# A change to a kernel

A Trainium2 kernel in raw Bass. Each change is traced through the code before it is run; then its result is given, and at the end why.

## The inputs

From the reference program:

~~~python
D_MODEL = 1024
BATCH = 1
SEQ = 256
DEPTH = 2
N_MIXERS = 3
BLOCK = 128
RMS_EPS = 1e-6
SWA_HEADS = 16
SWA_KV_HEADS = 2
SWA_HEAD_DIM = 64
SWA_WINDOW = 128
REL_BUCKETS = 32
REL_MAX_DIST = 128
SB_HEADS = 16
SB_HEAD_DIM = 64
MLA_HEADS = 16
MLA_NOPE_DIM = 64
MLA_ROPE_DIM = 32
MLA_V_DIM = 64
MLA_Q_RANK = 384
MLA_KV_RANK = 256
ROPE_THETA = 10000.0
FFN_DIM = 2816
N_EXPERTS = 8
TOP_K = 2
EXPERT_DIM = 3584
kernel_name = 'hybrid_swa_stickbreak_mla_moe_trunk'
_drawn_inputs = setup_inputs
def setup_inputs(seed: int = 0) -> dict:
    key = jax.random.key(seed)
    ks = jax.random.split(key, 24)
    f32 = jnp.float32
    nA, nB, nC = _n_layers_of(0), _n_layers_of(1), _n_layers_of(2)
    n_dense, n_moe = len(range(0, DEPTH, 2)), len(range(1, DEPTH, 2))
    def w(k, shape, fan_in):
        return jax.random.normal(k, shape, f32) * (fan_in ** -0.5)
    def gain(k, shape):
        return 1.0 + 0.02 * jax.random.normal(k, shape, f32)
    qkv_a = (SWA_HEADS + 2 * SWA_KV_HEADS) * SWA_HEAD_DIM
    mla_down = MLA_Q_RANK + MLA_KV_RANK + MLA_ROPE_DIM
    return {
        'x': jax.random.normal(ks[0], (BATCH, SEQ, D_MODEL), f32),
        'rel_bias': 0.5 * jax.random.normal(ks[1], (REL_BUCKETS, SWA_HEADS), f32),
        'attn_norm': gain(ks[2], (DEPTH, D_MODEL)),
        'ffn_norm': gain(ks[3], (DEPTH, D_MODEL)),
        'final_norm': gain(ks[4], (D_MODEL,)),
        'swa_w_qkv': w(ks[5], (nA, D_MODEL, qkv_a), D_MODEL),
        'swa_b_qkv': 0.02 * jax.random.normal(ks[6], (nA, qkv_a), f32),
        'swa_sinks': 0.5 * jax.random.normal(ks[7], (nA, SWA_HEADS), f32),
        'swa_w_o': w(ks[8], (nA, SWA_HEADS * SWA_HEAD_DIM, D_MODEL), SWA_HEADS * SWA_HEAD_DIM),
        'sb_w_qkv': w(ks[9], (nB, D_MODEL, 3 * SB_HEADS * SB_HEAD_DIM), D_MODEL),
        'sb_w_o': w(ks[10], (nB, SB_HEADS * SB_HEAD_DIM, D_MODEL), SB_HEADS * SB_HEAD_DIM),
        'mla_w_down': w(ks[11], (nC, D_MODEL, mla_down), D_MODEL),
        'mla_q_norm': gain(ks[12], (nC, MLA_Q_RANK)),
        'mla_w_uq': w(ks[13], (nC, MLA_Q_RANK, MLA_HEADS * (MLA_NOPE_DIM + MLA_ROPE_DIM)), MLA_Q_RANK),
        'mla_kv_norm': gain(ks[14], (nC, MLA_KV_RANK)),
        'mla_w_ukv': w(ks[15], (nC, MLA_KV_RANK, MLA_HEADS * (MLA_NOPE_DIM + MLA_V_DIM)), MLA_KV_RANK),
        'mla_w_o': w(ks[16], (nC, MLA_HEADS * MLA_V_DIM, D_MODEL), MLA_HEADS * MLA_V_DIM),
        'ffn_w_gate': w(ks[17], (n_dense, D_MODEL, FFN_DIM), D_MODEL),
        'ffn_w_up': w(ks[18], (n_dense, D_MODEL, FFN_DIM), D_MODEL),
        'ffn_w_down': w(ks[19], (n_dense, FFN_DIM, D_MODEL), FFN_DIM),
        'moe_router': w(ks[20], (n_moe, D_MODEL, N_EXPERTS), D_MODEL),
        'moe_w_gate': w(ks[21], (n_moe, N_EXPERTS, D_MODEL, EXPERT_DIM), D_MODEL),
        'moe_w_up': w(ks[22], (n_moe, N_EXPERTS, D_MODEL, EXPERT_DIM), D_MODEL),
        'moe_w_down': w(ks[23], (n_moe, N_EXPERTS, EXPERT_DIM, D_MODEL), EXPERT_DIM),
    }
def setup_inputs(seed=0):
    import zlib
    import numpy as np
    out = dict(_drawn_inputs(seed))
    spreads = {}
    factors = {'final_norm': 2.872, 'swa_sinks': 5.349}
    for name, (base, spread) in spreads.items():
        noise = np.random.default_rng([zlib.crc32(name.encode()), seed]).standard_normal(out[name].shape)
        drawn = base * np.exp(spread * noise) if base else spread * noise
        out[name] = __import__('jax').numpy.asarray(drawn.astype(out[name].dtype))
    for name, factor in factors.items():
        out[name] = (out[name] * factor).astype(out[name].dtype)
    return out
~~~

## The kernel

This version passes the check below. Parts that the changes do not touch are left out, as marked.

~~~python
from contextlib import ExitStack
import numpy as np
import concourse.bass as bass
from concourse import mybir
F32 = mybir.dt.float32
F32R = mybir.dt.float32r
I32 = mybir.dt.int32
U32 = mybir.dt.uint32
ALU = mybir.AluOpType
ACT = mybir.ActivationFunctionType
AX = mybir.AxisListType
P = 128
SEQ, D = 256, 1024
TB = SEQ // P
DT = D // P
HALF = 512
DH = D // HALF
# ... lines 18 to 21 left out
GROUP = 4
# ... lines 23 to 27 left out
QUAD = 32
GROUPS = P // QUAD
CHUNKS = 3
CAP = CHUNKS * QUAD
# ... lines 32 to 34 left out
SPAN_TILES = SPAN // P
OUT = D // GROUPS
SLOTS = 8
SLOT = EDIM
# ... lines 39 to 52 left out
HALF_T = DT // 2
# ... lines 54 to 63 left out
        kind, b = name[1:]
        return kind != "down" and b < FFN_BLOCKS - 1 and (kind, b) != ("gate", 0)
    return name in (("q1", 1), ("k1", 0), ("k1", 1))
def unit_ends():
    ends, at = [], {}
    def add(name, *keys):
# ... lines 70 to 74 left out
    for kind, b in block_order(FFN_BLOCKS):
# ... lines 76 to 113 left out
    for tb in range(TB):
# ... lines 115 to 132 left out
        self.at, self.fills, self.frees, self.next = {}, [0] * 8, [0] * 8, 0
    def use(self, key, bank=None, counted=True):
        if bank is None:
            bank = self.next
            self.next = (bank + 1) % 8
        self.at[key] = (bank, self.fills[bank], self.frees[bank])
        self.fills[bank] += 1
        self.frees[bank] += counted
LAST = H // GROUP - 1
def plan():
# ... lines 143 to 171 left out
    for tb, bank in enumerate((4, 5)):
        u.use(("wo0", 0, tb), bank)
    u.use(("oT0", 1), 6)
    for tb, bank in enumerate((2, 7)):
# ... lines 176 to 186 left out
        for kind in ("gate", "up"):
# ... lines 188 to 194 left out
    for tb in range(TB):
# ... lines 196 to 211 left out
        for tb in range(TB):
# ... lines 213 to 215 left out
    for dh in range(DH):
        for tb in range(TB):
            u.use(("wo1", dh, tb), (4, 5, 0, 1)[2 * dh + tb])
    transposed("xT", (2, 3, 6, 7))
    u.use("quad logits", 4)
    u.use("logits", 5)
    u.use("places", 0)
    u.use(("first gather", 0), 1)
    u.use(("first gather", 1), 5)
    u.use("first slots", 7)
    fills, frees = list(u.fills), list(u.frees)
    for kind in ("g", "u"):
        for b in range(2 * CHUNKS):
            u.use((kind, b), b)
        if kind == "g":
# ... lines 231 to 243 stand in the diff
    def __init__(self, engine, sem):
        self.engine, self.sem, self.n, self.i, self.each = engine, sem, 0, None, 0
    def mark(self, instruction):
        instruction.then_inc(self.sem, 1)
        self.n += 1
    def settle(self):
        self.engine.wait_ge(self.sem, self.n if self.i is None else self.i * self.each + self.n)
# ... lines 251 to 256 left out
def build(nc, a):
    ctx = ExitStack()
    with ctx:
        def sb(name, shape, dt=F32):
            return ctx.enter_context(nc.sbuf_tensor(name, shape, dt))
        def sem(name):
            return ctx.enter_context(nc.semaphore(name))
        unit_size = HALF_T * HALF
        raw_area = sb("raw_area", [P, RAW * unit_size])
        x = sb("x", [P, TB, D])
        h = sb("h", [P, TB, D])
        qT = sb("qT", [P, FT, SEQ])
        kv_area = sb("kv_area", [P, 4096])
# ... lines 270 to 277 left out
        gain_row = sb("gain_row", [P, D])
# ... lines 279 to 287 left out
        sumsq = sb("sumsq", [P, TB, DH])
# ... lines 289 to 301 left out
        crowd = sb("crowd", [P, 8])
        posm = sb("posm", [P, TB, E])
        comb = sb("comb", [P, TB, E])
        pcol = sb("pcol", [P, TB, 1])
        top = sb("top", [P, TB, E])
# ... lines 307 to 317 stand in the diff
        with nc.sbuf_tensor("split_area", [P, split_size + input_size + 6 * HALF], F32R) as split_area:
            pass
        late_area = sb("late_area", [P, split_size + input_size + 6 * HALF])
        def place_of(area, n):
            return area[:, n * unit_size:(n + 1) * unit_size].rearrange("p (t n) -> p t n", t=HALF_T)
# ... lines 323 to 325 left out
        inT = split_area[:, split_size:split_size + input_size].rearrange("p (a t s) -> p a t s", a=2, t=DT)
# ... lines 327 to 329 left out
        slots = [area[:, n * SLOT:(n + 1) * SLOT] for area in (raw_area, late_area) for n in range(SLOTS // 2)]
        first_rows = gain_row[0:2 * DT, HALF + SEQ:HALF + SEQ + P]
        minus_ones = early_area[:, 0:P]
        other_rows = early_area[0:OTHERS, P:2 * P]
        router = early_area[:, :].rearrange("p (t e) -> p t e", t=DT)
        ident = ident_tile[:, :]
        tri = consts[:, C_TRI:C_TRI + P]
        before = consts[:, C_BEFORE:C_BEFORE + P]
# ... lines 338 to 341 left out
        bias_mask = kv_area[:, :].rearrange("p (h k) -> p h k", h=H)
# ... lines 343 to 345 left out
        gains = [c for n in range(2) for c in (first_columns[:, n * DT:(n + 1) * DT],
# ... lines 347 to 357 left out
        kT = kv_area[:, 0:2048].rearrange("p (t s) -> p t s", t=FT)
        v_sb = kv_area[:, 2048:4096].rearrange("p (t s) -> p t s", t=TB)
# ... lines 360 to 372 left out
        act_up = work[:, 0:CHUNKS * SPAN].rearrange("p (c f) -> p c f", c=CHUNKS)
        w0 = CHUNKS * SPAN
        place = work[:, w0:w0 + TB * CAP].rearrange("p (t s) -> p t s", t=TB)
        w0 += TB * CAP
        x_gained = [work[:, w0 + n * HALF:w0 + (n + 1) * HALF] for n in range(TB)]
        w0 = (SLOTS // 2) * SLOT
        gathered = late_area[:, w0:w0 + DT * CAP].rearrange("p (t s) -> p t s", t=DT)
# ... lines 380 to 400 stand in the diff
        high_done = sem("high_done")
        low_done = sem("low_done")
        units_used = sem("units_used")
        minus_sinks_ready = sem("minus_sinks_ready")
        first_biases_ready = sem("first_biases_ready")
# ... lines 406 to 436 left out
        h_ready = sem("h_ready")
# ... lines 438 to 457 left out
        h_stored = sem("h_stored")
        weights_ready = sem("weights_ready")
        rows_gathered = sem("rows_gathered")
        slots_ready = sem("slots_ready")
        pool_steps = sem("pool_steps")
# ... lines 463 to 468 left out
        def begin(pe, key, i=None):
            b, _, n = USES[key]
            if looped(key):
                pe.wait_ge(psum_free[b], i * FREES[b] + n)
            elif n > 0:
                pe.wait_ge(psum_free[b], n)
            return bank[:, b, :]
        def filled(ins, key):
            ins.then_inc(psum_full[USES[key][0]], 1)
        def full(eng, key, i=None):
            b, n, _ = USES[key]
            eng.wait_ge(psum_full[b], i * FILLS[b] + (n + 1) if looped(key) else n + 1)
            return bank[:, b, :]
        def freed(ins, key):
            ins.then_inc(psum_free[USES[key][0]], 1)
        def taken(eng, key, i=None):
            b, _, n = USES[key]
            eng.wait_ge(psum_free[b], i * FREES[b] + (n + 1) if looped(key) else n + 1)
# ... lines 487 to 498 left out
        for kind in ("gate", "up"):
            for n in range(2):
                narrow[AT[("ffn", kind, FFN_BLOCKS - 1)] + n] = FFN - (FFN_BLOCKS - 1) * HALF
        def make_high(act, n):
# ... lines 503 to 507 left out
            nc.scalar.copy(high[n % SPLIT][:, :, 0:c], raw[r][:, :, 0:c]).then_inc(high_done, 1)
        def make_high_halves(act, n):
            r, c = n % RAW, narrow.get(n, HALF)
            act.wait_ge(raw_full[r], 16)
            for part, signal in ((0, half_high), (1, high_done)):
                tiles = slice(part * HALF_T // 2, (part + 1) * HALF_T // 2)
                nc.scalar.copy(high[n % SPLIT][:, tiles, 0:c], raw[r][:, tiles, 0:c]).then_inc(signal, 1)
        def make_low_halves(dve, n, halves):
            r, c = n % RAW, narrow.get(n, HALF)
            for part, made, signal in ((0, half_high, half_low), (1, high_done, low_done)):
                dve.wait_ge(made, halves if part == 0 else n + 1)
# ... lines 519 to 551 left out
        def _(sp):
            for tb in range(TB):
                sp.dma_start(x[:, tb, :], a["x"][0, tb * P:(tb + 1) * P, :]).then_inc(x_loaded[tb], 16)
            def load(n, dst, src):
                if n >= RAW:
                    sp.wait_ge(low_done, n - RAW + 1)
                sp.dma_start(dst, src).then_inc(raw_full[n % RAW], 16)
            def row_half(n, w, k, c0, c1):
                r0 = k * HALF_T * P
# ... lines 561 to 570 left out
            def quarters(n, w, c0):
                for k in range(2):
                    for dh in range(DH):
                        m, r0, lo = n + DH * k + dh, k * HALF_T * P, c0 + dh * HALF
                        load(m, raw[m % RAW][:, :, :],
                             w[r0:r0 + HALF_T * P, lo:lo + HALF].rearrange("(t p) n -> p t n", p=P))
            def rows(n, w, r0, r1):
# ... lines 578 to 583 left out
            sp.dma_start(consts[:, P:C_COLS], a["consts"][:, P:C_COLS]).then_inc(consts_loaded, 16)
            deep_half(AT["q0"] + 2, w, HALF)
            sp.wait_ge(rows_stored, 16)
            sp.dma_start(hankel,
                         bass.AP(bias_dram, 1, [[1, P], [2 * WINDOW, H], [1, WINDOW]])).then_inc(hankel_loaded, 16)
            deep_half(AT["q0"] + 3, w, HALF + SEQ)
            quarters(AT["wo0"], a["swa_w_o"][0], 0)
            for kind, b in block_order(FFN_BLOCKS):
# ... lines 592 to 594 left out
                else:
                    (rows if kind == "down" else columns)(AT[("ffn", kind, b)], a["ffn_w_" + kind][0], lo, hi)
# ... lines 597 to 599 left out
            quarters(AT["v1"], a["sb_w_qkv"][0], 2 * D)
            quarters(AT["wo1"], a["sb_w_o"][0], 0)
            def slot_clear(m):
                if m < SLOTS // 2:
                    last = -(-(m + 1) * SLOT // unit_size)
                    sp.wait_ge(low_done, N_MOE - RAW + last)
                else:
                    full(sp, ("wo1", 0 if m == SLOTS // 2 else DH - 1, TB - 1))
            def expert_loads(e, i):
                for m in range(LOADS):
                    if m >= SLOTS:
                        load_used(sp, m - SLOTS, 0 if i is None else i)
                    elif i is None:
                        slot_clear(m)
                    else:
                        load_used(sp, m - SLOTS + LOADS, i - 1)
# ... lines 616 to 623 stand in the diff
                    w = a["moe_w_down"][0][bass.ds(e, 1), r0:r0 + SPAN, :].rearrange("o f d -> (o f) d")
                    middle = SPAN_TILES // 2 * P
                    half = w[middle:middle + P, part * HALF:(part + 1) * HALF]
                    tiles = w[0:middle, :] if part == 0 else w[middle + P:SPAN, :]
                    if part == 1:
                        sp.dma_start(slot[:, 0:HALF], half).then_inc(arrived, 16)
                    c0 = part * HALF
                    sp.dma_start(slot[:, c0:c0 + middle * D // P].rearrange("p (t n) -> p t n", n=D),
                                 tiles.rearrange("(t p) n -> p t n", p=P)).then_inc(arrived, 16)
                    if part == 0:
                        sp.dma_start(slot[:, SLOT - HALF:SLOT], half).then_inc(arrived, 16)
            expert_loads(0, None)
            with sp.Fori(1, E) as i:
                expert_loads(i, i)
            sp.wait_ge(items_ready, 1)
            items = sp.value_load(n_items[0:1, 0:1], min_val=E, max_val=PASSES * E)
            with sp.If(items > E):
                with sp.Fori(E, items, E) as before_pass:
                    with sp.Fori(0, E) as e:
                        expert_loads(e, before_pass + e)
            sp.wait_ge(summed, (items - 1) * SUMS + SUM_STARTS)
            for tb in range(TB):
                sp.dma_start(x[:, tb, :], sum_rows(tb * P, (tb + 1) * P)).then_inc(x_back, 16)
            for tb in range(TB):
                for dh in range(DH):
                    if dh == 0:
                        sp.wait_ge(h_ready, TB * DH * (len(NORMS) - 1 - LATE) + tb + 1)
                    else:
                        sp.wait_ge(half_scaled, tb + 1)
                    cols = slice(dh * HALF, (dh + 1) * HALF)
                    sp.dma_start(a["out"][0, tb * P:(tb + 1) * P, cols], h[:, tb, cols]).then_inc(stored, 16)
            sp.wait_ge(stored, 16 * TB * DH)
        @block.gpsimd
        def _(pool):
# ... lines 658 to 672 left out
            for n in range(2):
                heads = slice(n * H // 2, (n + 1) * H // 2)
# ... lines 675 to 680 left out
            taken(pool, "columns")
# ... lines 682 to 686 left out
            nc.gpsimd.tensor_tensor(router[:, :, 0:E], router[:, :, 0:E],
                                    gains[3].unsqueeze(2).to_broadcast([P, DT, E]), ALU.mult).then_inc(router_ready, 1)
            for n in range(FT):
                pool.wait_ge(fail_ready, n + 1)
                if n >= 2:
                    for half in range(2):
                        full(pool, ("z", n - 2, half))
# ... lines 694 to 711 stand in the diff
                pool.wait_ge(summed, i * SUMS + SUM_STARTS)
                for c in range(CHUNKS):
                    if c != 1:
                        taken(pool, ("y", c // 2), i)
                    pool.sem_inc(pool_steps, 1)
                    pool.indirect_dma_start(out=sum_dram[:, :],
                                            out_offset=bass.IndirectOffsetOnAxis(slot_row[c][:, 0:1], 0),
                                            in_=y_sb[:, c, :], in_offset=None, compute_op=ALU.add).then_inc(summed, 16)
            rows_for_next(items - 1)
            pool.wait_ge(gain_loaded, 16 * (len(NORMS) - LATE))
            pool.wait_ge(x_added, DH)
            nc.gpsimd.tensor_tensor(x_gained[0], x[:, 0, HALF:D], gain_row[:, HALF:D], ALU.mult).then_inc(half_gained[0], 1)
        @block.scalar
        def _(act):
            def load_gain(k):
                name, layer = NORMS[k]
                row = a[name].rearrange("(o d) -> o d", o=1) if layer is None else a[name][layer:layer + 1]
                if k > LATE:
                    act.wait_ge(h_ready, TB * DH * (k - LATE))
                act.dma_start(gain_row[:, :], row.to_broadcast([P, D])).then_inc(gain_loaded, 16)
# ... lines 732 to 734 left out
            steps = Steps(act, act_steps)
            def added(name):
                return lambda tb, dh: taken(act, (name, dh, tb))
# ... lines 738 to 783 left out
            def input_part_high(name, j):
                b = full(act, (name, j))
                nc.scalar.copy(inT_high[:, 2 * j:2 * j + 2, :].rearrange("p t s -> p (t s)"), b).then_inc(input_high_ready, 1)
# ... lines 787 to 858 left out
            def ffn_high(b):
# ... lines 860 to 868 left out
                nc.scalar.copy(hidden(b)[0], f_prod[:, 0:cols]).then_inc(f_high_ready, 1)
# ... lines 870 to 929 left out
            def routed_part(j):
                b = full(act, ("xT", j))
                freed(nc.scalar.copy(routed[:, 2 * j:2 * j + 2, :].rearrange("p t s -> p (t s)"), b), ("xT", j))
            norm(3, added("wo1"), lambda: (routed_part(1), routed_part(3)))
            nc.scalar.preload_act_table(ACT.Exp)
            load_gain(4)
# ... lines 936 to 955 stand in the diff
                item(i)
            k = len(NORMS) - 1
            nc.scalar.preload_act_table(ACT.Sqrt)
            for n in range(TB * DH):
                act.wait_ge(x_added, n + 1)
                squares(n // DH, n % DH)
            act.wait_ge(total_sq_ready, TB * (k + 1))
            nc.scalar.activation(root[:, :], total_sq[:, :], ACT.Sqrt, scale=1.0 / D, bias=eps[:, :]).then_inc(root_ready, TB)
            act.wait_ge(rstd_ready, 1)
            for tb in range(TB):
                act.wait_ge(half_gained[tb], 1)
                nc.scalar.mul(h[:, tb, HALF:D], x_gained[tb], rstd[:, k, tb:tb + 1]).then_inc(half_scaled, 1)
        @block.vector
        def _(dve):
            V = nc.vector
            steps = Steps(dve, dve_steps)
# ... lines 972 to 976 left out
            def add_to_x(key, tb, dh, i=None, scale=None):
                b = full(dve, key, i)
                part = x[:, tb, dh * HALF:(dh + 1) * HALF]
                if scale is None:
                    ins = V.tensor_tensor(part, part, b, ALU.add)
                else:
                    ins = V.scalar_tensor_tensor(part, b, scale, part, ALU.mult, ALU.add)
                freed(ins, key)
# ... lines 985 to 988 left out
            def norm(k, name=None, unit=None):
                def sum_of_halves(tb, sums):
                    dve.wait_ge(sumsq_ready, sums)
                    V.tensor_tensor(total_sq[:, tb:tb + 1], sumsq[:, tb, 0:1], sumsq[:, tb, 1:2],
                                    ALU.add).then_inc(total_sq_ready, 1)
# ... lines 994 to 999 left out
                def scaled(tb, halves=range(DH)):
                    for dh in halves:
                        cols = slice(dh * HALF, (dh + 1) * HALF)
                        V.scalar_tensor_tensor(h[:, tb, cols], x[:, tb, cols], rstd[:, k, tb:tb + 1], gain_row[:, cols],
                                               ALU.mult, ALU.mult).then_inc(h_ready, 1)
# ... lines 1005 to 1028 left out
            def input_part_low(name, j):
                inputs[0] += 1
                dve.wait_ge(input_high_ready, inputs[0])
                part = slice(2 * j, 2 * j + 2)
# ... lines 1033 to 1043 left out
            def row_scales(k, unit=None):
                dve.wait_ge(sumsq_ready, TB * DH * (k + 1))
                V.tensor_tensor(total_sq[:, :], sumsq[:, :, 0], sumsq[:, :, 1], ALU.add).then_inc(total_sq_ready, TB)
# ... lines 1047 to 1051 left out
                V.tensor_tensor(diagonal, ident.unsqueeze(1).to_broadcast([P, TB, P]),
                                rstd[:, k, :].unsqueeze(2).to_broadcast([P, TB, P]), ALU.mult).then_inc(diagonal_ready, 1)
# ... lines 1054 to 1059 left out
            def late_norm(k, name, unit, early, scales=(None, None)):
                def add(dh, tb):
# ... lines 1062 to 1104 left out
            V.tensor_scalar(minus_sinks[:, :].rearrange("p (g f j) -> p g f j", g=H // GROUP, f=2),
                            sinks[:, :].rearrange("p (g j f) -> p g f j", g=H // GROUP, f=2),
                            -1.0, None, ALU.mult).then_inc(minus_sinks_ready, 1)
            spread_scales(0)
            b = full(dve, "columns")
            V.tensor_scalar(first_biases[:, :], b[:, 0:2], SCALE, None, ALU.mult).then_inc(first_biases_ready, 1)
# ... lines 1111 to 1121 left out
            def biased(g):
# ... lines 1123 to 1125 left out
                for kind, c0, c1 in (("s1", 0, 2 * P), ("s0", 2 * P, 3 * P)):
                    for half in range(2):
                        first = GROUP * g + half
# ... lines 1129 to 1156 left out
            V.tensor_tensor(qT[:, 0:2, :], b.rearrange("p (t s) -> p t s", t=2), by_token(spread),
                            ALU.mult).then_inc(first_queries_ready, 1)
# ... lines 1159 to 1199 left out
            for kind, b in block_order(FFN_BLOCKS):
                if whole_depth(("ffn", kind, b)):
                    for c in range(2):
                        cols = slice(c * HALF, (c + 1) * HALF)
                        n = AT[("ffn", kind, b)] + c
                        if kind == "gate":
                            halves_added(("fg", b, c), n, f_gate[:, cols])
                            gate = f_gate[:, cols].rearrange("p (t s) -> p t s", t=2)
                            V.tensor_tensor(gate, gate, by_token(spread), ALU.mult).then_inc(gate_scaled, 1)
                        else:
# ... lines 1210 to 1213 left out
                            V.tensor_tensor(f_prod[:, cols], f_silu[:, cols], f_up[:, cols], ALU.mult).then_inc(prod_ready, 1)
# ... lines 1215 to 1236 left out
                elif kind == "down" and b < FFN_BLOCKS - 2:
                    ffn_low(b + 1)
                    if b == 1:
                        V.tensor_scalar(mask_scale[:, :], ident, -MASKED, None, ALU.mult).then_inc(masks_ready, 1)
# ... lines 1241 to 1244 left out
            for j in range(FT // 2):
                if j >= 2:
                    sums = head_sums[j % 2]
                    halves_added(("q1", j), AT["q1"] + j, sums)
                    V.scalar_tensor_tensor(qT[:, 2 * j:2 * j + 2, :], sums.rearrange("p (t s) -> p t s", t=2), SCALE,
                                           by_token(spread), ALU.mult, ALU.mult).then_inc(heads_ready, 1)
# ... lines 1251 to 1257 left out
            def keys_scaled(j):
                V.tensor_tensor(kT[:, 2 * j:2 * j + 2, :], head_sums[j % 2].rearrange("p (t s) -> p t s", t=2),
                                by_token(spread), ALU.mult).then_inc(heads_ready, 1)
# ... lines 1261 to 1311 left out
            def link(ins):
                steps.mark(ins)
                steps.settle()
# ... lines 1315 to 1326 left out
            freed(V.tensor_tensor(logits, b[:, 0:TB * E].rearrange("p (t e) -> p t e", t=TB), wide(rstd[:, 3, :]), ALU.mult),
                  "logits")
            taken(dve, "logits")
            for tb in range(TB):
                ins = V.max(top[:, tb, :], logits[:, tb, :])
            link(ins)
            for tb in range(TB):
                ins = V.max_index(top_at[:, tb, :], top[:, tb, :], logits[:, tb, :])
            link(ins)
            link(V.tensor_copy(R[2], top_at[:, :, :]))
# ... lines 1337 to 1340 left out
            link(ins)
            V.tensor_tensor(R[6], R[1], R[4], ALU.add).then_inc(picks_ready, 1)
            last_scaled[1]()
            b = full(dve, "places")
            link(V.scalar_tensor_tensor(posm[:, :, :], b[:, 0:TB * E].rearrange("p (t e) -> p t e", t=TB), 1.0, R[6],
                                        ALU.add, ALU.mult))
            for tb in range(TB):
                ins = V.tensor_scalar(place[:, tb, :], iota[:, 1:CAP + 1], posm[:, tb, 0:1], None, ALU.is_equal)
            ins.then_inc(place_ready, 1)
            last_scaled[2]()
            def choose(e):
                steps.mark(V.tensor_copy(pcol[:, :, :], posm[:, :, e]))
                steps.settle()
                for tb in range(TB):
                    ins = V.tensor_scalar(place[:, tb, :], iota[:, 1:CAP + 1], pcol[:, tb, :], None, ALU.is_equal)
# ... lines 1356 to 1370 stand in the diff
                link(V.tensor_tensor(slot_spare[:, :], slot_spare[:, :], slot_rows, ALU.add))
                for c in range(CHUNKS):
                    V.tensor_copy(slot_row[c][:, :], slot_spare[:, c:c + 1]).then_inc(slots_ready, 1)
                here = posm[:, :, bass.ds(i & (E - 1), 1)]
                steps.mark(V.tensor_scalar(here, here, -float(CAP), None, ALU.add))
# ... lines 1376 to 1383 stand in the diff
                    weight = slot_sum[:, b // 2, 1:2]
                    freed(V.scalar_tensor_tensor(swiglu_part(b), p[:, 0:PART], weight, swiglu_part(b), ALU.mult, ALU.mult),
                          ("u", b))
# ... lines 1387 to 1393 stand in the diff
                for c in range(CHUNKS):
                    ins = V.tensor_scalar(place_back[:, c, :], iota, slot_token[:, c:c + 1], None, ALU.is_equal)
                ins.then_inc(place_back_ready, 1)
                dve.wait_ge(x_back, 16 * TB)
                for tb in range(TB):
                    dve.wait_ge(scattered, tb + 1)
                    for dh in range(DH):
                        first = tb * GROUPS + 2 * dh
                        part = x[:, tb, dh * HALF:(dh + 1) * HALF].rearrange("p (q n) -> p q n", q=2)
                        V.tensor_tensor(part, part, bank[:, first:first + 2, 0:OUT], ALU.add).then_inc(x_added, 1)
            ins = V.tensor_reduce(crowd[:, 0:1], b[:, TB * E:(TB + 1) * E], axis=AX.X, op=ALU.max)
            freed(ins, "places")
            taken(dve, "places")
            for n in range(1, PASSES):
                V.tensor_scalar(crowd[:, n:n + 1], crowd[:, 0:1], float(n * CAP), float(E), ALU.is_gt, ALU.mult)
            link(V.memset(crowd[:, PASSES:PASSES + 1], float(E)))
            link(V.tensor_reduce(crowd[:, PASSES + 1:PASSES + 2], crowd[:, 1:PASSES + 1], axis=AX.X, op=ALU.add))
            V.tensor_copy(n_items[:, :], crowd[:, PASSES + 1:PASSES + 2]).then_inc(items_ready, 1)
            dve.wait_ge(gap_exp, 1)
            link(V.tensor_scalar(K[6], K[5], 1.0, None, ALU.add))
            link(V.reciprocal(K[7], K[6]))
            link(V.tensor_tensor(K[8], K[5], K[7], ALU.mult))
            link(V.tensor_tensor(R[7], R[1], wide(K[7]), ALU.mult))
# ... lines 1417 to 1427 stand in the diff
                steps.loop(i, 7)
                item(i)
                steps.end()
            steps.after(items - 1)
            last_rows_added()
            k = len(NORMS) - 1
            dve.wait_ge(gain_loaded, 16 * (k - LATE + 1))
            dve.wait_ge(x_added, TB * DH)
            V.tensor_tensor(x_gained[1], x[:, 1, HALF:D], gain_row[:, HALF:D], ALU.mult).then_inc(half_gained[1], 1)
            dve.wait_ge(sumsq_ready, len(NORM_ORDER) * (k + 1))
            V.tensor_tensor(total_sq[:, :], sumsq[:, :, 0], sumsq[:, :, 1], ALU.add).then_inc(total_sq_ready, TB)
# ... lines 1439 to 1441 left out
            for tb in range(TB):
                V.scalar_tensor_tensor(h[:, tb, 0:HALF], x[:, tb, 0:HALF], rstd[:, k, tb:tb + 1], gain_row[:, 0:HALF],
                                       ALU.mult, ALU.mult).then_inc(h_ready, 1)
        @block.tensor
        def _(pe):
            def mm(out, lhsT, rhs, start, stop, **kw):
                return nc.tensor.matmul(out, lhsT, rhs, start=start, stop=stop, **kw)
# ... lines 1449 to 1593 left out
            def keys_and_values_flipped():
# ... lines 1595 to 1597 left out
                for tb in range(TB):
                    ins = mm(b[:, tb * P:(tb + 1) * P], kv_rows[:, tb, 0:KV * HD], flip, tb == 0, tb == TB - 1,
                             skip_group_check=True)
# ... lines 1601 to 1700 left out
            def ffn_down(b):
                n0 = AT[("ffn", "down", b)]
                pe.wait_ge(f_low_ready, b + 1)
                for k in range(end(("ffn", "down", b)) - n0 + 1):
# ... lines 1705 to 1707 left out
                    steps = [(tb, s, dh) for tb in range(TB) for s in range(2) for dh in range(DH)]
                    if b == FFN_BLOCKS - 1:
                        steps = [(tb, s, dh) for dh in range(DH) for tb in range(TB) for s in range(2)]
                    for tb, s, dh in steps:
                        key = ("fy", dh, tb)
                        first = b == 0 and k == 0 and s == 0
# ... lines 1714 to 1738 left out
            def sb_scores(n):
# ... lines 1740 to 1748 left out
                for half in range(2):
                    diagonal = z[half].rearrange("p (k s) -> p k s", k=TB)[:, :, 0:P]
                    ins = mm(diagonal, mask_scale[:, :], mask_tri[:, :].unsqueeze(1).to_broadcast([P, TB, P]), False, False,
                             skip_group_check=True)
# ... lines 1753 to 1825 left out
            for dh in range(DH):
                for tb in range(TB):
                    taken(pe, ("wo1", dh, tb))
                    for t in range(dh * HALF_T, (dh + 1) * HALF_T):
                        key = ("xT", t // 2)
                        b = begin(pe, key) if tb == 0 and t % 2 == 0 else bank[:, USES[key][0], :]
                        c = t % 2 * SEQ + tb * P
                        ins = nc.tensor.transpose(b[:, c:c + P], x[:, tb, t * P:(t + 1) * P], ident)
                        if tb == TB - 1 and t % 2 == 1:
                            filled(ins, key)
            pe.wait_ge(router_ready, 1)
            b = begin(pe, "quad logits")
            for t in range(DT):
                if t % 2 == 0:
                    taken(pe, ("xT", t // 2))
                j = t % 4
                ins = mm(b[j * QUAD:(j + 1) * QUAD, 0:SEQ], router[:, t, :], routed[:, t, :], t < 4, t >= 4,
                         skip_group_check=True)
            filled(ins, "quad logits")
            b = begin(pe, "logits")
            taken(pe, "quad logits")
            for tb in range(TB):
                ins = mm(b[:, tb * E:(tb + 1) * E], quad_logits[:, tokens(tb)], fold, tb == 0, tb == TB - 1,
                         skip_group_check=True)
            filled(ins, "logits")
            keep_clock("places", 1)
            pe.wait_ge(picks_ready, 1)
            chosen = route[:, 6, :, :].rearrange("p t e -> p (t e)")
            b = begin(pe, "places")
            mm(b[:, 0:2 * E], before, chosen, True, False, skip_group_check=True)
            mm(b[:, E:3 * E], ones[:, :], chosen, False, False, skip_group_check=True)
            filled(mm(b[:, 2 * E:3 * E], ones[:, :], chosen[:, 0:E], False, True, skip_group_check=True), "places")
            def first_gather():
                for q in range(2):
                    pe.wait_ge(h_ready, TB + 1 + q)
                    b = begin(pe, ("first gather", q))
# ... lines 1862 to 1878 stand in the diff
                b = begin(pe, key, i)
                for tb in range(TB):
                    for c in range(CHUNKS):
                        ins = mm(b[quad(c), 0:3], place[:, tb, quad(c)], token[:, tb, :], tb == 0, tb == TB - 1,
                                 skip_group_check=True)
                filled(ins, key)
            def load(m, i):
                pe.wait_ge(load_full[m % SLOTS], i * LANDED[-1] + LANDED[m // SLOTS])
                return slots[m % SLOTS]
# ... lines 1888 to 1890 left out
            def gate_or_up(kind, m0, i):
                def part(b, t, w):
                    key = (kind, b)
                    out = begin(pe, key, i) if t == 0 else bank[:, USES[key][0], :]
                    w = w.rearrange("p (b j f) -> p j b f", j=GROUPS, f=QUAD)
                    for j in range(GROUPS):
                        ins = mm(out[quad(j), 0:PART].rearrange("p (b f) -> p b f", f=QUAD), gathered[:, t, quad(b // 2)],
                                 w[:, j, b % 2 * BLOCKS // 2:(b % 2 + 1) * BLOCKS // 2, :], t == 0, t == DT - 1,
                                 skip_group_check=True)
                    if t == DT - 1:
                        filled(ins, key)
                    return ins
                joint = DT if kind == "g" else DT - 2
                for t in range(joint):
                    w = load(m0 + t, i)
                    for b in range(2 * CHUNKS):
                        ins = part(b, t, w)
                    load_done(ins, m0 + t)
                last = [(t, load(m0 + t, i)) for t in range(joint, DT)]
                for b in range(2 * CHUNKS):
                    for t, w in last:
                        ins = part(b, t, w)
                        if b == 2 * CHUNKS - 1:
                            load_done(ins, m0 + t)
            def expert_down(i):
                for j in range(GROUPS):
                    m = 2 * DT + 2 * j
                    w = [load(m, i), None]
                    for s in range(SPAN_TILES):
                        if s == SPAN_TILES // 2:
                            w[1] = load(m + 1, i)
                        for c in range(CHUNKS):
                            n = j * SPAN_TILES + s
                            if n % (BLOCKS // 2) == 0:
                                pe.wait_ge(hidden_ready, i * (2 * CHUNKS) + (2 * c + n // (BLOCKS // 2) + 1))
                            first, final = (j, s) == (0, 0), (j, s) == (GROUPS - 1, SPAN_TILES - 1)
                            key = ("y", c // 2)
                            out = begin(pe, key, i) if first and c != 1 else bank[:, USES[key][0], :]
                            cols = slice(c % 2 * OUT, (c % 2 + 1) * OUT)
                            for q in range(GROUPS):
                                part, c0 = divmod(s * D + q * OUT, SLOT)
                                ins = mm(out[quad(q), cols], hidden_turned[:, c, n * QUAD:(n + 1) * QUAD], w[part][:, c0:c0 + OUT],
                                         first and c != 1, final, skip_group_check=True)
                            if final and c > 0:
                                filled(ins, key)
# ... lines 1936 to 1945 stand in the diff
                slot_sums("next", i)
                gate_or_up("u", DT, i)
                expert_down(i)
            def last_scattered(i):
# ... lines 1950 to 1957 stand in the diff
                            ins = mm(bank[:, tb * GROUPS + q, 0:OUT], place_back[quad(q), c, tokens(tb)],
                                     y_sb[quad(q), c, :], c == 0, c == CHUNKS - 1, skip_group_check=True)
                    ins.then_inc(scattered, 1)
            keep_clock(("first gather", 1), 1)
            pe.wait_ge(place_ready, 1)
            first_gather()
            pe.wait_ge(weights_ready, 1)
            slot_sums("first slots")
# ... lines 1966 to 1972 stand in the diff
INPUTS = ["x", "rel_bias", "attn_norm", "ffn_norm", "final_norm", "swa_w_qkv", "swa_b_qkv", "swa_sinks", "swa_w_o",
          "sb_w_qkv", "sb_w_o", "ffn_w_gate", "ffn_w_up", "ffn_w_down", "moe_router", "moe_w_gate", "moe_w_up",
          "moe_w_down"]
def kernel(**inputs):
    import concourse.bacc as bacc
# ... lines 1978 to 1982 left out
    a = {name: nc.dram_tensor(f"in_{name}", v.shape, F32, kind="ExternalInput").ap() for name, v in arrays.items()}
    a["out"] = nc.dram_tensor("result", (1, SEQ, D), F32, kind="ExternalOutput").ap()
# ... lines 1985 to 1987 left out
~~~

## The check

Each version is built for the chip and then run in the instruction-level simulator with its race detector on. The run must end, and the outputs must be finite and agree with the reference within bounds. A version can fail by a data race, a semaphore race, a deadlock, NaN or inf, wrong values, a read of memory that it has not written, or a refusal by the build. The simulator fills memory that was never written with NaN and refuses most reads of bytes that still belong to an earlier tile.

## Change 1, to the kernel above

~~~diff
--- before.py
+++ after.py
@@ -231,13 +231,11 @@
             u.use("next", 7)
     for n in range(2):
         u.use(("y", n), 6 + n)
-    u.use(("gather", 0), 1)
-    u.use(("gather", 1), 5)
     fills = [b - a for a, b in zip(fills, u.fills)]
     frees = [b - a for a, b in zip(frees, u.frees)]
     return u.at, fills, frees
 USES, FILLS, FREES = plan()
-IN_LOOP = {"g", "u", "y", "next", "gather"}
+IN_LOOP = {"g", "u", "y", "next"}
 def looped(key):
     return (key if isinstance(key, str) else key[0]) in IN_LOOP
 class Steps:
@@ -307,11 +305,13 @@
         top_at = sb("top_at", [P, TB, E], U32)
         token = sb("token", [P, TB, 3])
         next_slots = sb("next_slots", [P, 3])
+        next_sum = sb("next_sum", [P, CHUNKS, 3])
         slot_sum = sb("slot_sum", [P, CHUNKS, 3])
+        quarter = sb("quarter", [P, CHUNKS])
         slot_spare = sb("slot_spare", [P, CHUNKS])
         slot_row = [sb(f"slot_row{c}", [P, 1], I32) for c in range(CHUNKS)]
         slot_token = sb("slot_token", [P, CHUNKS])
-        next_token = sb("next_token", [P, 1], I32)
+        next_row = [sb(f"next_row{c}", [P, 1], I32) for c in range(CHUNKS)]
         n_items = sb("n_items", [P, 1], I32)
         split_size = 2 * SPLIT * unit_size
         input_size = 2 * DT * SEQ
@@ -380,21 +380,26 @@
         w0 = split_size + input_size
         hidden_turned = late_area[:, w0:w0 + CHUNKS * SPAN].rearrange("p (c f) -> p c f", c=CHUNKS)
         y_sb = qT[:, 0:CHUNKS, 0:OUT]
-        h_rows = kv_area[0:CAP, 0:D]
+        h_by_quarters = h[:, :, :].rearrange("p b (q t f) -> p b t q f", q=GROUPS, t=DT)
+        h_rows = kv_area[:, 0:CHUNKS * OUT].rearrange("p (c n) -> p c n", c=CHUNKS)
         quad_logits = kv_area[:, D:D + SEQ]
         place_back = kv_area[:, D:D + CHUNKS * SEQ].rearrange("p (c s) -> p c s", c=CHUNKS)
         slot_rows = consts[:, C_SLOT:C_SLOT + CHUNKS]
         minus_slot_rows = consts[:, C_SLOT + CHUNKS:C_SLOT + 2 * CHUNKS]
         bank = ctx.enter_context(nc.psum_tensor("bank", [P, 8, HALF], F32))
         bias_dram = nc.dram_tensor("bias_dram", [H, 2 * WINDOW], F32)
-        h_dram = nc.dram_tensor("h_dram", [SEQ, D], F32)
+        h_dram = nc.dram_tensor("h_dram", [SEQ * GROUPS, OUT], F32)
         sum_dram = nc.dram_tensor("sum_dram", [(SEQ + CAP) * GROUPS, OUT], F32)
+        def whole_rows(dram, r0, r1):
+            return dram[r0 * GROUPS:r1 * GROUPS, :].rearrange("(r q) n -> r (q n)", q=GROUPS)
         def sum_rows(r0, r1):
-            return sum_dram[r0 * GROUPS:r1 * GROUPS, :].rearrange("(r q) n -> r (q n)", q=GROUPS)
+            return whole_rows(sum_dram, r0, r1)
         load_full = [sem(f"load_full{n}") for n in range(SLOTS)]
         loads_used = sem("loads_used")
         scattered = sem("scattered")
         hidden_ready = sem("hidden_ready")
+        next_rows_ready = sem("next_rows_ready")
+        gathered_ready = sem("gathered_ready")
         x_added = sem("x_added")
         place_back_ready = sem("place_back_ready")
         raw_full = [sem(f"raw_full{n}") for n in range(RAW)]
@@ -616,8 +621,8 @@
                     slot, arrived = slots[m % SLOTS], load_full[m % SLOTS]
                     if m < 2 * DT:
                         kind, t = ("gate", "up")[m // DT], m % DT
-                        src = a["moe_w_" + kind][0][bass.ds(e, 1), t * P:(t + 1) * P, :].rearrange("o d f -> (o d) f")
-                        sp.dma_start(slot, src).then_inc(arrived, 16)
+                        src = a["moe_w_" + kind][0][bass.ds(e, 1), :, :].rearrange("o (q t f) n -> t (o q) f n", q=GROUPS, t=DT)
+                        sp.dma_start(slot, src[t]).then_inc(arrived, 16)
                         continue
                     j, part = (m - 2 * DT) // 2, m % 2
                     r0 = j * SPAN
@@ -694,18 +699,18 @@
                 nc.gpsimd.tensor_copy(fail_high[n % 2], soft[n % 2]).then_inc(fail_high_ready, 1)
             for tb in range(TB):
                 pool.wait_ge(h_ready, (tb + 1) * DH)
-                rows = slice(tb * P, (tb + 1) * P)
-                pool.dma_start(h_dram[rows, :], h[:, tb, :]).then_inc(h_stored, 16)
+                pool.dma_start(whole_rows(h_dram, tb * P, (tb + 1) * P), h[:, tb, :]).then_inc(h_stored, 16)
                 pool.dma_start(sum_rows(tb * P, (tb + 1) * P), x[:, tb, :]).then_inc(summed, 16)
             pool.dma_start(sum_rows(SEQ, SEQ + CAP), x[0:CAP, 0, :]).then_inc(summed, 16)
             pool.wait_ge(h_stored, 16 * TB)
             pool.wait_ge(items_ready, 1)
             items = pool.value_load(n_items[0:1, 0:1], min_val=E, max_val=PASSES * E)
             def rows_for_next(i):
-                taken(pool, "next", i)
-                pool.sem_inc(pool_steps, 1)
-                pool.indirect_dma_start(out=h_rows, out_offset=None, in_=h_dram[:, :],
-                                        in_offset=bass.IndirectOffsetOnAxis(next_token[0:CAP, 0:1], 0)).then_inc(rows_gathered, 16)
+                pool.wait_ge(next_rows_ready, i * CHUNKS + CHUNKS)
+                for c in range(CHUNKS):
+                    pool.sem_inc(pool_steps, 1)
+                    pool.indirect_dma_start(out=h_rows[:, c, :], out_offset=None, in_=h_dram[:, :],
+                                            in_offset=bass.IndirectOffsetOnAxis(next_row[c][:, 0:1], 0)).then_inc(rows_gathered, 16)
             with pool.Fori(0, items - 1) as i:
                 rows_for_next(i)
                 pool.wait_ge(slots_ready, i * CHUNKS + CHUNKS)
@@ -936,20 +941,17 @@
             act.wait_ge(gap_ready, 1)
             nc.scalar.activation(picks[:, 5, :], picks[:, 4, :], ACT.Exp).then_inc(gap_exp, 1)
             nc.scalar.preload_act_table(ACT.Silu)
-            def gathered_part(name, i=None):
-                b = full(act, (name, 0), i)
-                freed(nc.scalar.copy(gathered[:, 0:4, :], b[:, 0:4 * CAP].rearrange("p (t s) -> p t s", t=4)), (name, 0))
             def item(i):
                 for b in range(2 * CHUNKS):
                     p = full(act, ("g", b), i)
                     freed(nc.scalar.activation(swiglu_part(b), p[:, 0:PART], ACT.Silu), ("g", b))
-                gathered_part("gather", i)
                 act.wait_ge(summed, i * SUMS + SUM_STARTS)
                 p = full(act, ("y", 0), i)
                 freed(nc.scalar.copy(y_sb[:, 0:2, :], p.rearrange("p (c n) -> p c n", c=2)), ("y", 0))
                 p = full(act, ("y", 1), i)
                 freed(nc.scalar.copy(y_sb[:, 2, :], p[:, 0:OUT]), ("y", 1))
-            gathered_part("first gather")
+            b = full(act, ("first gather", 0))
+            freed(nc.scalar.copy(gathered[:, 0:4, :], b[:, 0:4 * CAP].rearrange("p (t s) -> p t s", t=4)), ("first gather", 0))
             act.wait_ge(items_ready, 1)
             items = act.value_load(n_items[0:1, 0:1], min_val=E, max_val=PASSES * E)
             with act.Fori(0, items) as i:
@@ -1356,15 +1358,15 @@
                 ins.then_inc(place_ready, 1)
             def choose_weights(e):
                 V.tensor_copy(token[:, :, 1:2], comb[:, :, e]).then_inc(weights_ready, 1)
-            def gathered_part(name, i=None):
-                b = full(dve, (name, 1), i)
-                freed(V.tensor_copy(gathered[:, 4:8, :], b[:, 0:4 * CAP].rearrange("p (t s) -> p t s", t=4)), (name, 1))
+            def slots_spread():
+                steps.settle()
+                for j in range(GROUPS):
+                    for c in range(CHUNKS):
+                        ins = V.tensor_copy(next_sum[j * QUAD:(j + 1) * QUAD, c, :], next_slots[c * QUAD:(c + 1) * QUAD, :])
+                link(ins)
             def item(i):
                 dve.wait_ge(summed, i * SUMS + SUM_STARTS)
-                for j in range(GROUPS):
-                    for c in range(CHUNKS):
-                        ins = V.tensor_copy(slot_sum[j * QUAD:(j + 1) * QUAD, c, :], next_slots[c * QUAD:(c + 1) * QUAD, :])
-                link(ins)
+                link(V.tensor_copy(slot_sum[:, :, :], next_sum[:, :, :]))
                 link(V.tensor_tensor(slot_spare[:, :], slot_sum[:, :, 2], minus_slot_rows, ALU.mult))
                 link(V.scalar_tensor_tensor(slot_spare[:, :], slot_sum[:, :, 0], float(GROUPS), slot_spare[:, :],
                                             ALU.mult, ALU.add))
@@ -1376,8 +1378,12 @@
                 choose(bass.ds((i + 1) & (E - 1), 1))
                 choose_weights(bass.ds((i + 1) & (E - 1), 1))
                 p = full(dve, "next", i)
-                steps.mark(V.tensor_copy(next_slots[0:CAP, :], p[0:CAP, 0:3]))
-                freed(V.tensor_copy(next_token[0:CAP, :], p[0:CAP, 0:1]), "next")
+                freed(V.tensor_copy(next_slots[0:CAP, :], p[0:CAP, 0:3]), "next")
+                taken(dve, "next", i)
+                slots_spread()
+                for c in range(CHUNKS):
+                    V.scalar_tensor_tensor(next_row[c][:, :], next_sum[:, c, 0:1], float(GROUPS), quarter[:, c:c + 1],
+                                           ALU.mult, ALU.add).then_inc(next_rows_ready, 1)
                 for b in range(2 * CHUNKS):
                     p = full(dve, ("u", b), i)
                     taken(dve, ("g", b), i)
@@ -1387,7 +1393,10 @@
                     taken(dve, ("u", b), i)
                     V.transpose(hidden_turned[:, b // 2, b % 2 * PART:(b % 2 + 1) * PART],
                                 swiglu_part(b)).then_inc(hidden_ready, 1)
-                gathered_part("gather", i)
+                dve.wait_ge(rows_gathered, i * (16 * CHUNKS) + 16 * CHUNKS)
+                for c in range(CHUNKS):
+                    V.transpose(gathered[:, :, c * QUAD:(c + 1) * QUAD],
+                                h_rows[:, c, :].rearrange("p (t f) -> p t f", t=DT)).then_inc(gathered_ready, 1)
             def last_rows_added():
                 link(V.tensor_scalar(slot_token[:, :], slot_sum[:, :, 2], -float(SEQ), float(SEQ), ALU.mult, ALU.add))
                 link(V.tensor_tensor(slot_token[:, :], slot_token[:, :], slot_sum[:, :, 0], ALU.add))
@@ -1417,11 +1426,13 @@
             link(V.tensor_tensor(R[8], R[4], wide(K[8]), ALU.mult))
             link(V.tensor_tensor(comb[:, :, :], R[7], R[8], ALU.add))
             choose_weights(slice(0, 1))
-            gathered_part("first gather")
+            b = full(dve, ("first gather", 1))
+            freed(V.tensor_copy(gathered[:, 4:8, :], b[:, 0:4 * CAP].rearrange("p (t s) -> p t s", t=4)), ("first gather", 1))
             b = full(dve, "first slots")
-            steps.mark(V.tensor_copy(next_slots[0:CAP, :], b[0:CAP, 0:3]))
-            steps.settle()
-            freed(V.tensor_copy(next_token[0:CAP, :], b[0:CAP, 0:1]), "first slots")
+            freed(V.tensor_copy(next_slots[0:CAP, :], b[0:CAP, 0:3]), "first slots")
+            taken(dve, "first slots")
+            slots_spread()
+            link(V.tensor_tensor(quarter[:, :], slot_rows, minus_slot_rows, ALU.add))
             dve.wait_ge(items_ready, 1)
             items = dve.value_load(n_items[0:1, 0:1], min_val=E, max_val=PASSES * E)
             with dve.Fori(0, items) as i:
@@ -1862,17 +1873,9 @@
                     for n in range(4):
                         for tb in range(TB):
                             t = 4 * q + n
-                            ins = mm(b[:, n * CAP:(n + 1) * CAP], h[:, tb, t * P:(t + 1) * P], place[:, tb, :],
+                            ins = mm(b[:, n * CAP:(n + 1) * CAP], h_by_quarters[:, tb, t, :, :], place[:, tb, :],
                                      tb == 0, tb == TB - 1)
                     filled(ins, ("first gather", q))
-            def transposed_rows(i):
-                pe.wait_ge(rows_gathered, i * 16 + 16)
-                for q in range(2):
-                    b = begin(pe, ("gather", q), i)
-                    for n in range(4):
-                        t = 4 * q + n
-                        ins = nc.tensor.transpose(b[:, n * CAP:(n + 1) * CAP], h_rows[:, t * P:(t + 1) * P], ident[0:CAP, 0:CAP])
-                    filled(ins, ("gather", q))
             def quad(j):
                 return slice(j * QUAD, (j + 1) * QUAD)
             def slot_sums(key, i=None):
@@ -1936,10 +1939,11 @@
                         if s == SPAN_TILES // 2:
                             load_done(ins, m)
                     load_done(ins, m + 1)
-                    if j == 1:
-                        transposed_rows(i)
-            def item(i):
-                begin(pe, ("g", 1), i)
+            def item(i, first=False):
+                if first:
+                    taken(pe, ("first gather", 0))
+                else:
+                    pe.wait_ge(gathered_ready, i * CHUNKS)
                 gate_or_up("g", 0, i)
                 pe.wait_ge(place_ready, i + 2)
                 pe.wait_ge(weights_ready, i + 2)
@@ -1950,8 +1954,8 @@
                 pe.wait_ge(place_back_ready, 1)
                 for n in range(2):
                     taken(pe, ("y", n), i)
-                for q in range(2):
-                    taken(pe, ("gather", q), i)
+                for b in range(2 * CHUNKS):
+                    taken(pe, ("u", b), i)
                 for tb in range(TB):
                     for c in range(CHUNKS):
                         for q in range(GROUPS):
@@ -1966,7 +1970,7 @@
             pe.wait_ge(items_ready, 1)
             items = pe.value_load(n_items[0:1, 0:1], min_val=E, max_val=PASSES * E)
             for e in range(E - 1):
-                item(e)
+                item(e, e == 0)
             with pe.Fori(E - 1, items) as i:
                 item(i)
             last_scattered(items - 1)
~~~

### Trace

1. Hunks in order.
- `plan`: drops `("gather", 0/1)` from banks 1 and 5 and from `IN_LOOP`.
- Buffers: adds `next_sum`, `quarter`, `next_row[c]`; drops `next_token`.
- Views: adds `h_by_quarters`; `h_rows` becomes [128, 3, 256]; `h_dram` becomes [1024, 256]; semaphores `next_rows_ready` and `gathered_ready` are new.
- SP: gate/up weights load with rows ordered (q, f) for each t.
- Pool: three indirect gathers per item into `h_rows[:, c, :]`.
- ACT: loses its loop copy of `gathered`.
- DVE: `slots_spread`, three `next_row` writes, three transposes into `gathered`.
- PE: first gather takes `h_by_quarters[:, tb, t, :, :]` as lhsT; `transposed_rows` goes; `item` waits `gathered_ready`; `last_scattered` waits on `("u", b)`.

2. Bank counts. Banks 0 to 5 now fill and free twice per item (g, u), bank 6 once, bank 7 twice (next, y1). `FILLS` and `FREES` are computed from the same plan. For item i, `begin(pe, ("g", 1), i)` needs 2i + n frees, which is u of item i-1. The last scatter writes banks 0 to 7; y covers 6 and 7, and `taken(pe, ("u", b), i)` covers 0 to 5. Closed.

3. Layout. `gathered[32j+f, t, 32c+s]` must meet weight row 256j+32t+f. `"o (q t f) n -> t (o q) f n"` puts row 256q+32t+f on partition 32q+f. The DVE transposes 32x32 blocks, so it gives `gathered[32j+f, t, 32c+s] = h_rows[32j+s, c, 32t+f]`. With `next_row` = 4*token+j, that is h[token, 256j+32t+f]. The first gather's lhsT columns are (q, f), also column 256q+32t+f of h. All three agree.

4. Is `quarter` really j? Row for a filled slot is 4*token + `slot_rows` + `minus_slot_rows`, the formula already used for `slot_row`, and the scatter needs 4*token+j there. So the sum is j. An empty slot has token 0 and reads row j, in bounds.

5. Shape of the weight DMA: destination [128, 3584], source [4, 32, 3584]. Element counts are equal, in the same order. The Trainium skill does not state a shape-equality rule for the builder, so this stays a small build risk. The DMA page's choice of k makes this at most 4 engines, a cost only.

6. DVE step count against `steps.loop(i, 7)`: slot_sum 1, multiply 2, add token 3, add rows 4, `here` 5, `choose` 6, `slots_spread` 7. The removed `next_slots` mark is replaced by that last link. Closed. `next_slots` is visible to the spread through `taken(dve, "next", i)`.

7. Gather chain, item 0: DVE raises `next_rows_ready` to 3; Pool issues three gathers; DVE waits 48 on `rows_gathered`, all three complete; `gathered_ready` reaches 3; PE item 1 waits 3. Item 1: Pool waits 6, DVE 96, PE item 2 waits 6. The last item waits 48*items, which `rows_for_next(items - 1)` supplies. `next_row` is rewritten only after the previous 48 has arrived. Overwriting `h_rows` needs the next item's `next_rows_ready`, which follows the transposes on the strict-FIFO DVE. `gathered` is overwritten only after DVE has waited for all six u banks, whose last fills are the last reads. Scatter i needs y of item i, and Pool issues gather i before it, so no cycle appears.

8. First item. `taken(pe, ("first gather", 0))` protects t = 0 to 3 of `gathered`; `begin` for `("g", 5)` at t = 0 waits for bank 5's first-gather free, before t = 4 is read. Closed.

9. Now the reads of h in the first gather. The waits are unchanged:
`pe.wait_ge(h_ready, TB + 1 + q)`, so q = 0 waits 3 and q = 1 waits 4. Four increments belong to norm 3, one per (tb, dh) half, from `V.scalar_tensor_tensor(h[:, tb, cols], ...).then_inc(h_ready, 1)`. Pool's `pool.wait_ge(h_ready, (tb + 1) * DH)` shows the count starts there: 2 for tb 0, 4 for tb 1. So value 3 leaves one half of tb 1 outstanding.
The old lhsT at q = 0 was `h[:, tb, t * P:(t + 1) * P]`, t = 0 to 3, columns 0 to 511 only: three increments sufficed if the missing one was columns 512 to 1023 of tb 1.
The new lhsT at q = 0 is `h_by_quarters[:, tb, t, :, :]`: t = 0 takes columns 0-31, 256-287, 512-543, 768-799. It touches both halves for both tb, so all four increments are needed, yet it waits for three.

10. Does another wait on PE cover the fourth half? Before `first_gather()` stands `pe.wait_ge(place_ready, 1)`. On DVE, `ins.then_inc(place_ready, 1)` comes immediately before `last_scaled[2]()`, while `last_scaled[1]()` comes before the "places" read. The bodies of `last_scaled` are left out, but the placing fits the last half of h being written after `place_ready`. `begin(pe, ("first gather", 0))` waits on bank 1's earlier frees, from `("wo1", 1, 1)`'s addition to x, before norm 3. `keep_clock`'s body is left out; its printed key and bank names show nothing about h. The later wait of 4 comes only at q = 1, after all eight q = 0 matmuls. Pool's wait of 4 orders Pool, not PE. The suspicion therefore stands: DVE writes h[:, 1, 512:1024] while PE may read it, with no order between them.

11. Remaining places. `h_rows` now uses partitions 96 to 127 of `kv_area`, columns 0 to 767; layer 1's keys there were read by PE long before DVE's first `next_rows_ready`. `quad_logits` and `place_back` start at column 1024, no overlap. The new SBUF tensors are tens of bytes per partition.

12. Weighing. Bank counts, steps, layout and the loop's gather chain hold. The fault is the first gather at q = 0: the new column order reads both halves of h under a wait sized for one half. The detector should meet it before any output is compared; stale values would be the secondary effect. The DMA shape and 3-D transpose operands are lesser build risks. The forecast is a data race on h between DVE's last scaling and PE's first gather.

Verdict before the run: it fails with a data race (chance of passing: 5 in 100).

### Result

The version was refused by the build.

~~~text
AssertionError: matmul: the stationary operand (lhsT) lowers to [[2048, 128], [256, 4], [1, 32]], which must be a [K, M] pattern with exactly one free dimension (got 3 dims including the partition dim); slice or rearrange lhsT so its free dims merge (the compiler back end: "RHS AP can only have one free dimension")
  line 1456, in build: @block.tensor
  line 1967, in _: first_gather()
  line 1876, in first_gather: ins = mm(b[:, n * CAP:(n + 1) * CAP], h_by_quarters[:, tb, t, :, :], place[:, tb, :],
  line 1459, in mm: return nc.tensor.matmul(out, lhsT, rhs, start=start, stop=stop, **kw)
~~~

## Trying a fix

The message says that the stationary operand has three dimensions, [[2048, 128], [256, 4], [1, 32]], where one free dimension is allowed. The change's new lhsT `h_by_quarters[:, tb, t, :, :]` takes four runs of 32 columns, 256 apart, and these cannot merge; the old 128 columns were contiguous. A repair must keep output partition 32j+f holding column 256j+32t+f. One matmul per j with 32 contiguous columns, written to `quad(j)`, does so, as `slot_sums` already does by quadrants; reordering h itself would disturb its stores and norms. The same new order makes every t read both halves of h, as step 9 found, so `TB + 1 + q`, which is 3 at q = 0, must become `TB * DH`, 4.

~~~diff
--- before.py
+++ after.py
@@ -1869,11 +1869,12 @@
             def first_gather():
                 for q in range(2):
-                    pe.wait_ge(h_ready, TB + 1 + q)
+                    pe.wait_ge(h_ready, TB * DH)
                     b = begin(pe, ("first gather", q))
                     for n in range(4):
-                        for tb in range(TB):
-                            t = 4 * q + n
-                            ins = mm(b[:, n * CAP:(n + 1) * CAP], h_by_quarters[:, tb, t, :, :], place[:, tb, :],
-                                     tb == 0, tb == TB - 1)
+                        t = 4 * q + n
+                        for j in range(GROUPS):
+                            for tb in range(TB):
+                                ins = mm(b[quad(j), n * CAP:(n + 1) * CAP], h_by_quarters[:, tb, t, j, :], place[:, tb, :],
+                                         tb == 0, tb == TB - 1)
                     filled(ins, ("first gather", q))
             def quad(j):
~~~

Each lhsT is now 128 by 32 with one free dimension. With tb innermost, each accumulation closes before the next opens in its quadrant, so clearing the written-bits harms no partial sum. The wait for 4 orders all halves of h before the reads and was already reached at q = 1, so no cycle is added. Remaining risks are faults the build error hid: the three-dimensional DVE transposes and the gather's new rows. A pass is likelier than not. Chance of passing: 77 in 100.

The patched version passed the check.

The run confirms that the build takes the split matmuls and that the whole patched version passes; it was not run on a chip. The patch cures the fault. It gives up an overlap: the `tb` 0 matmuls at q = 0 need only the first two increments of `h_ready`, yet wait for four. No run tested the wait change apart from the matmul change, so the race of step 9 was never shown by itself. That the wait for 4 was reached before at q = 1 does not alone rule out a cycle, because there it came after the fill of q = 0. The patched run ended, so there was no cycle.

## Why change 1 failed

The deciding rule is stated by the message: a stationary operand is a [K, M] pattern with one free dimension. Two dims merge only where a run of the inner one ends at the next start of the outer one, and a run of QUAD = 32 columns does not reach a start OUT = 256 further on. Before the change the slice `h[:, tb, t * P:(t + 1) * P]` was one run of 128 columns, which protected these lines.

On a chip. The build refuses this version, so no program exists and nothing reaches a chip.

The trace in hindsight. Step 3 treated `h_by_quarters[:, tb, t, :, :]` as a column order only and never asked whether two free dims are a legal stationary operand. Step 12 put "3-D transpose operands" among the lesser build risks and left out this matmul. The shapes were printed, and the lhsT operands of the kernel's other printed matmuls were slices with one free dim.

Step 9's arithmetic is sound: at q = 0 the new operand needs both halves of h for both tb, under `pe.wait_ge(h_ready, TB + 1 + q)`, which is 3 of 4. Whether the fourth increment can come after those reads rests on the left-out bodies of `last_scaled`, as step 10 noted. Step 12 forecast that the detector would meet the race; the build stopped first, so that race was not run. The patched version does not have it: it waits for `TB * DH`, which is 4, at both q.

Step 5 left the three-dim DMA source, `src[t]` of shape [4, 32, 3584], as a small build risk; the patched version keeps those lines and builds.

To carry over. When a change gives a matmul a new stationary operand, write out the stationary operand's [step, count] pairs and confirm that the free dims merge into one before tracing any semaphore. Then recount the producers whose columns that operand touches.
